# A change to a kernel

A Trainium2 kernel in raw Bass. Each change is traced through the code before it is run; then its result is given, and at the end why.

## The inputs

From the reference program:

~~~python
D_MODEL = 2048
BATCH = 1
SEQ = 256
DEPTH = 1
MIX_WIDTH = D_MODEL
HEAD_DIM = 128
ATTN_WIDTH = MIX_WIDTH // 2
ATTN_HEADS = ATTN_WIDTH // HEAD_DIM
POOL_WIDTH = MIX_WIDTH - ATTN_WIDTH
POOL_WINDOWS = (2, 4, 8, 16)
POOL_GROUPS = len(POOL_WINDOWS)
POOL_GROUP_WIDTH = POOL_WIDTH // POOL_GROUPS
IN_WIDTH = 3 * ATTN_WIDTH + POOL_WIDTH
MOBA_BLOCK = 256
MOBA_TOPK = 3
Q_CHUNK = 64
REL_BUCKETS = 32
REL_MAX_DIST = 1024
D_FF = 256 * ((8 * D_MODEL // 3 + 255) // 256)
CONV_WIDTH = 3
EPS = 1e-6
NEG = -1e30
DEPTH_2 = 2
N_META = 16
GRID_W = 64
EPS_2 = 1e-5
N_EVEN = (DEPTH_2 + 1) // 2
N_ODD = DEPTH_2 // 2
SSD_HEAD_DIM = 64
SSD_WIDTH = D_MODEL
SSD_HEADS = SSD_WIDTH // SSD_HEAD_DIM
SSD_GROUPS = 8
SSD_STATE = 128
SSD_GN = SSD_GROUPS * SSD_STATE
SSD_CONV = 5
SSD_CONV_CH = SSD_WIDTH + 2 * SSD_GN
CHUNK = 128
CONV_WIDTH_2 = D_MODEL
CONV_KERNEL = 31
IN_E = sum(IN_E_SIZES)
OUT_E = SSD_WIDTH + CONV_WIDTH_2
NA_HEAD_DIM = 64
NA_WIDTH = D_MODEL
NA_KH = 8
NA_KW = 16
def setup_inputs(seed=0):
    out = dict(first_inputs(seed))
    for name, value in second_inputs(seed + 1).items():
        if name != "x":
            out[name + "_2"] = value
    return out
def setup_inputs(seed=0):
    import zlib
    import numpy as np
    out = dict(_drawn_inputs(seed))
    spreads = {}
    factors = {'attn_norm_g': 3.832,
     'q_norm_g': 8.0,
     'k_norm_g': 8.0,
     'ffn_norm_g': 3.633,
     'conv_b': 7.642,
     'e_norm_g_2': 3.909,
     'e_conv_b_2': 3.938,
     'e_ssd_norm_g_2': 6.029,
     'e_dw_b_2': 8.0,
     'e_ln_g_2': 8.0,
     'e_ln_b_2': 8.0,
     'o_norm_g_2': 8.0,
     'o_rpb_2': 8.0,
     'final_norm_g_2': 22.183,
     'e_D_2': 64.0}
    for name, (base, spread) in spreads.items():
        noise = np.random.default_rng([zlib.crc32(name.encode()), seed]).standard_normal(out[name].shape)
        drawn = base * np.exp(spread * noise) if base else spread * noise
        out[name] = __import__('jax').numpy.asarray(drawn.astype(out[name].dtype))
    for name, factor in factors.items():
        out[name] = (out[name] * factor).astype(out[name].dtype)
    return out
~~~

## The kernel

This version passes the check below. Parts that the changes do not touch are left out, as marked.

~~~python
from contextlib import ExitStack
import concourse.bass as bass
import numpy as np
from concourse import mybir
P = 128
D = 2048
KT = D // P
META = 16
SEQ = 256
TOK = META + SEQ
HEADS = 8
FF = 5632
# ... lines 13 to 18 stand in the diff
NPAIR = 16
TAPS = 31
BK = (P, P, TOK - 2 * P)
NK, NR, NC, NS = 176, 88, 40, 44
# ... lines 23 to 30 left out
ADD, SUB, MUL, MAX = ALU.add, ALU.subtract, ALU.mult, ALU.max
PHASES = {
    "pin": (4, 4, 2), "qkv": (4, 12, 6), "mix": (8, 4, 2), "up": (44, 4, 2), "down": (8, 12, 2),
    "dt": (1, 4, 1), "xbc": (1, 8, 4), "ssd": (3, 24, 12), "ssd6": (1, 12, 6), "ssd7": (1, 4, 2), "glu": (8, 12, 6), "outa": (4, 8, 4),
    "outb": (8, 4, 2), "na": (16, 8, 4), "naout": (8, 4, 2),
}
def first(phase, what):
    n = 0
    for name, shape in PHASES.items():
        if name == phase:
            return n
        n += shape[0] * shape[what]
    raise KeyError(phase)
# ... lines 44 to 58 left out
class Slot:
    def __init__(self, phase, i, j, k, pair, add):
        self.phase, self.i, self.j, self.k, self.pair, self.add = phase, i, j, k, pair, add
    def at(self, per, extra):
        n = per * self.add + extra
        return self.pair * (2 * per) + n if not isinstance(self.pair, int) else 2 * per * self.pair + n
# ... lines 65 to 69 left out
def program(nc, io):
    ctx = ExitStack()
    with ctx:
        base = 16512
        arena = [base]
        def at(name, cols, dtype=F32, offset=None):
            size = 2 if dtype == BF16 else 4
            shape, n = [P, cols], cols * size
            if offset is None:
                offset = arena[0]
# ... lines 80 to 87 stand in the diff
        LINES = 3 * 16
        th, tl = xhl[:, LINES:LINES + KT * SEQ], xhl[:, LINES + KT * SEQ:LINES + 2 * KT * SEQ]
        Y = arena[0]
        Y2 = Y + FT * SEQ * 4
        arena[0] = Y2 + FT * SEQ * 4 + 256
        vec = at("vec", NVEC)
# ... lines 94 to 120 stand in the diff
        qk = at("qk", 512, F32, b + 12288)
        qkn = at("qkn", 512, F32, b + 14336)
        sqq = at("sqq", 512, F32, b + 16384)
# ... lines 124 to 127 left out
        xsq = [at(f"xsq{n}", 8 * TOK, F32, (Y, Y2)[n]) for n in range(2)]
        sc = at("sc", 384, F32, U)
        pts = at("pts", 384, F32, U + 1536)
        sm = at("sm", 8, F32, U + 3072)
        yah = at("yah", KT * TOK, F32R, Y)
        yal = at("yal", KT * TOK, F32R, Y + 17408)
        zb = at("zb", KT * TOK, F32, Y + 34816)
        uc = at("uc", KT * TOK, F32, Y + 52224)
        ybh = at("ybh", KT * TOK, F32R, Y + 52224)
        ybl = at("ybl", KT * TOK, F32R, Y + 34816)
        w = Y + 69632
        s0 = Y + 34816
# ... lines 140 to 151 left out
        pad5 = [at(f"pad5{n}", TOK + 4, F32, (s0 + 51712, s0 + 52832, s0 + 54016, U + 2624)[n]) for n in range(4)]
        ea = at("ea", 8, F32, s0 + 53952)
        acs = at("acs", TOK, F32, U)
        dtr = at("dtr", 3 * 64, F32, U + 1088)
        acsr = at("acsr", 3 * 64, F32, U + 1088 + 768)
        za = [nv, nt]
# ... lines 158 to 161 left out
        u31 = at("u31", TOK + 30, F32, w + 5440)
        lsum = at("lsum", TOK, F32, w + 6656)
        lacc = at("lacc", TOK, F32, w + 8832)
# ... lines 165 to 172 stand in the diff
        qt = at("qt", SEQ, F32, n0 + 6144)
        kt_ = at("kt", 4 * 72, F32, n0 + 7168)
        nvt = at("nvt", 2 * NK, F32, n0 + 1536)
# ... lines 176 to 183 left out
        result = at("result", KT * SEQ, F32, n0 + 20480)
# ... lines 185 to 196 left out
        def sem(name):
            if name not in sems:
                sems[name] = ctx.enter_context(nc.semaphore(name))
            return sems[name]
        for s_ in range(RING):
            sem(f"raw_in{s_}")
        def chunk(phase, i, j):
            return i * PHASES[phase][1] + (first(phase, 1) + j)
        def turn(phase, i, j):
            return i * (PHASES[phase][1] // RING) + (first(phase, 1) + j) // RING
        def tile(phase, i, k):
            return i * PHASES[phase][2] + (first(phase, 2) + k)
        def pbank(phase, k):
            return bank[(first(phase, 2) + k) % 2]
        def wait_chunk_done(eng, phase, i, j):
# ... lines 212 to 217 stand in the diff
                self.begin()
            def begin(self, i=0, per=0, start=0):
                self.i, self.per, self.start, self.k = i, per, start, 0
# ... lines 221 to 231 left out
            def end(self, n=1):
                assert self.per in (0, self.k), f"{self.k} steps, not {self.per}"
                self.base += n * self.k
                self.begin()
        def tok(t, k, i, per, off, n, wide=TOK):
            if isinstance(i, int):
                o = (per * i + k) * wide + off
                return t[:, o:o + n]
            return t[:, bass.ds(i * (per * wide) + (k * wide + off), n)]
        def vcol(name, k=0, i=0, per=0, rows=P):
            o = VECS[name][0] + k
            if isinstance(i, int):
                return vec[0:rows, o + per * i:o + per * i + 1]
            return vec[0:rows, bass.ds(i * per + o, 1)]
        def ncol(t, k, i, per, rows=P):
            if isinstance(i, int):
                return t[0:rows, k + per * i:k + per * i + 1]
            return t[0:rows, bass.ds(i * per + k, 1)]
# ... lines 250 to 254 left out
        def _(sp):
            def load(phase, i, j, weights, tiles, k, off, width):
                s = j % RING
                sp.wait_ge(sem("lo_done"), chunk(phase, i, j) + 1)
                n = i * tiles + k
                src = weights[n] if isinstance(n, int) else \
                    weights[bass.ds(n, 1), :, :].rearrange("a p n -> p (a n)")
                sp.dma_start(raw[s][:, 0:width], src[:, off:off + width]).then_inc(sem(f"raw_in{s}"), 16)
            def stream(phase, weights, tiles, per_tile, width=CW, first_tile=0, between=()):
                n, chunks, _ = PHASES[phase]
                def body(i):
                    for j in range(chunks):
                        c = j % per_tile
                        wide = min(width, weights.shape[2] - c * width)
                        load(phase, i, j, weights, tiles, first_tile + j // per_tile, c * width, wide)
                if n == 1:
                    body(0)
                else:
                    from_ = 0
                    for to_, row in between:
                        with sp.Fori(from_, to_) as i:
                            body(i)
                        rpb_row(row)
                        from_ = to_
                    with sp.Fori(from_, n) as i:
                        body(i)
            def pin_load(n):
                tile_, half = (n % 4, n // 4) if n < 8 else (n // 2, n % 2)
                load("pin", n // 4, n % 4, io["w_p"], 2, tile_ - n // 4 * 2, half * CW, CW)
            def x_load(q):
                part = slice(XPARTS[q] * TOK, XPARTS[q + 1] * TOK)
                sp.dma_start(x[:, part], io["x_tok"][:, part]).then_inc(sem(f"x_in{q}"), 16)
            sp.dma_start(raw[0][:, 0:2 * P], io["w_p"][0][:, 0:2 * P]).then_inc(sem("raw_first"), 16)
            x_load(1)
            sp.dma_start(raw[0][:, 2 * P:CW], io["w_p"][0][:, 2 * P:CW]).then_inc(sem("raw_in0"), 16)
# ... lines 290 to 294 left out
            sp.dma_start(onehot[0:33, :], io["c_onehot"][0:33, :]).then_inc(sem("onehot_in"), 16)
            for n in range(4, 10):
                pin_load(n)
            sp.dma_start(ident[:, :], io["c_ident"]).then_inc(sem("consts_in"), 16)
            sp.dma_start(corr[:, :], io["c_corr"]).then_inc(sem("consts_in"), 16)
            for n in range(10, 16):
                pin_load(n)
            for n in range(4):
                for j in range(12):
                    load("qkv", n, j, io["w_qkv"], 6, j // 2, (j % 2) * CW, CW)
                if n == 0:
                    sp.dma_start(vec[:, NFIRST:NVEC], io["vecs"][:, NFIRST:NVEC]).then_inc(sem("vec_in2"), 16)
                if n == 1:
                    for m in range(2):
# ... lines 309 to 315 stand in the diff
            with sp.Fori(2, 8) as i:
                for j in range(4):
                    load("mix", i, j, io["w_mix"], 2, j // 2, (j % 2) * CW, CW)
            def rpb_row(n):
                src = bass.AP(tensor=io["rpb"].tensor, offset=(4 + n) * P,
                              ap=[[15 * P, 2 * NPAIR], [0, 64], [1, P]])
                sp.dma_start(nrows[:, n].rearrange("h (q n) -> h q n", q=64),
                             src).then_inc(sem("nrows_out"), 16)
            rpb_row(0)
            stream("up", io["w_up"], 2, 2, between=((11, 1), (22, 2), (33, 3)))
            rpb_row(4)
            stream("down", io["w_down"], 2, 6)
            stream("dt", io["w_dt"], 1, 4, 512)
            stream("xbc", io["w_ssm"], 0, 2)
            stream("ssd", io["w_ssm"], 12, 2, first_tile=4)
            stream("ssd6", io["w_ssm"], 0, 2, first_tile=40)
            stream("ssd7", io["w_ssm"], 0, 2, first_tile=46)
            rpb_row(5)
# ... lines 334 to 339 stand in the diff
                for j in range(4):
                    load("na", i, j, io["w_na"], 4, j // 2, (j % 2) * CW, CW)
                sp.wait_ge(sem("chunk_done"), chunk("na", 0, 0) + RING)
                sp.wait_ge(sem("btr_free"), i * 2 + 2)
                for h in range(2):
                    for r in range(4):
                        rows = nrows[bass.ds(i * 2 + h, 1), 3 - r:7 - r, 55:55 + 32 * (P - 1)]
                        rows = rows.rearrange("a r (c n) -> c (a r) n", n=P - 1)[:, :, 0:48]
                        sp.dma_start(btr[32 * r:32 * r + 32, 192 * h:192 * h + 192].rearrange(
                            "c (r n) -> c r n", r=4), rows).then_inc(sem("btr_in"), 16)
                for j in range(4, 8):
                    load("na", i, j, io["w_na"], 4, j // 2, (j % 2) * CW, CW)
            for n, (tile_, half) in enumerate(((0, 0), (1, 0), (2, 0), (0, 1), (1, 1), (2, 1), (3, 0), (3, 1))):
                load("naout", n // 4, n % 4, io["w_naout"], 0, tile_, half * CW, CW)
            with sp.Fori(2, 8) as i:
                for j in range(4):
                    load("naout", i, j, io["w_naout"], 2, j // 2, (j % 2) * CW, CW)
            for n, (lo_, hi_) in enumerate(STORES):
                sp.wait_ge(sem("result_ready"), n + 1)
                o = slice(lo_ * SEQ, hi_ * SEQ)
                sp.dma_start(io["out"][:, o], result[:, o]).then_inc(sem("stored"), 16)
            sp.wait_ge(sem("stored"), 16 * len(STORES))
        @block.gpsimd
        def _(pool):
# ... lines 364 to 378 left out
            G.dma_start(bt[:, :, 0:P], bass.AP(tensor=brows.tensor, offset=255, ap=[
                [HEADS * 384 - 1, P], [384, HEADS], [1, P]])).then_inc(sem("btab_in"), 16)
            G.dma_start(bt[:, :, P:384], bass.AP(tensor=brows.tensor, offset=127, ap=[
# ... lines 382 to 392 left out
            def mixed(g, src, shift):
                w_ = 2 << g
                edge = p3(src, 2 * g, 2 * g + 2, META, 2 * META, shift)
                gch.link(G.tensor_tensor(
                    edge, edge, corr[:, META * g:META * g + META].unsqueeze(1).to_broadcast([P, 2, META]), MUL))
# ... lines 398 to 402 left out
                for n in (2 * g, 2 * g + 1):
                    mean_, p_ = p3(src, n, n + 1, META, TOK, shift), p3(praw, n, n + 1, META, TOK)
                    behind_chunk()
                    ins = G.tensor_tensor(p_, mean_, p_, SUB)
# ... lines 407 to 409 left out
            pool.wait_ge(sem("bank_free"), tile("pin", 3, 1) + 3)
# ... lines 411 to 423 left out
            def clamp(g, k):
# ... lines 425 to 427 left out
                for h in range(2):
                    for n, (rows, o, w_) in enumerate(SEGS):
                        c, t0 = n * 64 + 4 * g + 2 * k + h, h * TOK + FROM[0][n]
                        ins = G.tensor_scalar(ef[k][0:rows, h * DW + o:h * DW + o + w_], bc[2 * k][0:rows, t0:t0 + w_],
                                              acsr[0:rows, c:c + 1], 0.0, SUB, ALU.min)
# ... lines 433 to 461 left out
                        pool.wait_ge(sem("folded"), 2 * g + k + 1)
                        decay_rows(g + 1, 2 * k + 1)
# ... lines 464 to 471 stand in the diff
                    split("glu", i, j)
            with pool.Fori(0, 4) as i:
                for j in range(8):
                    split("outa", i, j)
# ... lines 476 to 482 stand in the diff
            for h in range(2):
                for b_ in range(2):
                    ins = G.memset(by_row(btm, (2 * h + b_) * NK, (0, NC)[b_], 4), 0.0)
            ins.then_inc(sem("meta_ready"), 1)
            pool.wait_ge(sem("meta_ready"), 1)
            with pool.Fori(0, NPAIR) as i:
                pool.wait_ge(sem("btr_in"), i * 128 + 128)
                pool.wait_ge(sem("btm_free"), i + 1)
                for h in range(2):
                    raw_ = btr[:, 192 * h:192 * h + 192].rearrange("p (r n) -> p r n", r=4)
                    for b_ in range(2):
                        m_ = cmask[:, 4 * NC * b_:4 * NC * (b_ + 1)].rearrange("p (r n) -> p r n", r=4)
                        from_ = raw_[:, :, (8, 0)[b_]:(8, 0)[b_] + NC]
                        ins = G.tensor_tensor(by_row(btm, (2 * h + b_) * NK, (4, 0)[b_], NC), from_, m_, ADD)
                    ins.then_inc(sem("btr_free"), 1)
        @block.scalar
        def _(act):
# ... lines 500 to 503 left out
            act.dma_start(vec[:, 0:NFIRST], io["vecs"][:, 0:NFIRST]).then_inc(sem("vec_in"), 16)
            act.dma_start(x[:, 0:XPARTS[1] * TOK], io["x_tok"][:, 0:XPARTS[1] * TOK]).then_inc(sem("x_in0"), 16)
            EXP_LN, SILU, EXP_TANH, SIGMOID = 6, 18, 0, 2
            table(EXP_LN)
            A = nc.scalar
            ch = Chain(act, "act_steps")
            def split(phase, i, j, lead=LEAD):
# ... lines 511 to 517 stand in the diff
                A.activation(tok(result, k, i, 2, 0, SEQ, SEQ), tok(x, k, i, 2, META, SEQ), ACT.Identity,
                             scale=vcol("g_final", k, i, 2)).then_inc(sem("gained"), 1)
            def square(src, k, n):
                act.wait_ge(sem("acc_done"), n + 1)
                A.activation(sq[:, k * TOK:k * TOK + TOK], src, ACT.Square).then_inc(sem("sq_done"), 1)
            def norm(n, from_=0):
# ... lines 524 to 526 left out
                A.activation(nt[:, from_:TOK], bank[2][:, from_:TOK], ACT.Ln, scale=1.0 / D,
                             bias=eps[:, e:e + 1]).then_inc(sem("ln_done"), 1)
                act.wait_ge(sem("ln_done"), n + 1)
                A.activation(nt[:, from_:TOK], nt[:, from_:TOK], ACT.Exp, scale=-0.5).then_inc(sem("r0_ready"), 1)
            def gate(out, src, func, ready, scale=1.0):
                A.activation(out, src, func, scale=scale).then_inc(sem(ready), 1)
            def residual(phase, ph):
                def body(i, last=False, begun=False):
                    for j in range(PHASES[phase][1]):
                        if not (last and j >= PHASES[phase][1] - LEAD) and not (begun and j == 0):
                            split(phase, i, j)
                        half = PHASES[phase][1] // 2
                        if j % half == half - 1:
                            k = j // half
                            evacuated(phase, i, k)
                            square(tok(x, k, i, 2, 0, TOK), k, i * 2 + (16 * ph + k))
                            if phase == "naout":
                                gained(i, k)
                if phase == "naout":
                    with act.Fori(2, 7) as i:
                        body(i)
                    body(7, last=True)
                elif phase == "down":
                    body(0, begun=True)
                    with act.Fori(1, 7) as i:
                        body(i)
                    table(EXP_LN)
                    body(7)
                else:
                    with act.Fori(2 if phase == "mix" else 0, 8) as i:
                        body(i)
# ... lines 558 to 564 stand in the diff
                    A.activation(th[:, n * SEQ:n * SEQ + SEQ], x[:, n * TOK + META:n * TOK + TOK], ACT.Identity,
                                 scale=vcol("g_attn", n)).then_inc(sem("xh_ready"), 1)
            def squares(q):
                m = 4 * (q % 2) * TOK
# ... lines 569 to 579 stand in the diff
                first_hi(j)
            scaled_hi(3)
            scaled_hi(4)
# ... lines 583 to 593 left out
            def probs(h):
                act.wait_ge(sem("sc_ready"), h)
                A.activation(sc[:, 0:P], sc[:, 0:P], ACT.Exp, bias=sm[:, 0:1],
                             accum_out=sm[:, 2:3])
                A.activation(sc[:, P:384], sc[:, P:384], ACT.Exp, bias=sm[:, 1:2],
                             accum_out=sm[:, 3:4]).then_inc(sem("exp_done"), 1)
            def probs_out(h):
                act.wait_ge(sem("pt_done"), h)
                A.copy(pts[:, :], bank[5][:, 0:384]).then_inc(sem("pts_ready"), 1)
            def rsqrt(h):
                act.wait_ge(sem("vq_ready"), h)
                ch.link(A.activation(nq[:, :], vq[:, :], ACT.Ln))
                A.activation(nq[:, :], nq[:, :], ACT.Exp, scale=-0.5).then_inc(sem("r0q"), 1)
            def pool_hi(g):
                act.wait_ge(sem("pool_mm"), g + 1)
                for half in range(2):
                    n = 2 * g + half
                    ins = A.activation(fh[:, (8 + n) * SEQ:(9 + n) * SEQ],
# ... lines 612 to 614 left out
            def qkv(i, before=True, pooled=False):
                for j in range(12):
# ... lines 617 to 621 left out
                    if jj == 4:
                        evacuated("qkv", i, 3 * m + 1)
                        A.activation(sqq[:, :], qk[:, :], ACT.Square).then_inc(sem("sqq_ready"), 1)
# ... lines 625 to 632 left out
            with act.Fori(2, 4) as i:
# ... lines 634 to 638 left out
            with act.Fori(1, 3) as i:
# ... lines 640 to 693 left out
            A.activation(dtb[0:64, :], dta[0:64, :], ACT.Exp, scale=-1.0).then_inc(sem("dt_exp"), 1)
# ... lines 695 to 857 left out
            def nprobs(i, m):
                act.wait_ge(sem("nsc_ready"), i * 4 + (m - 3))
                A.activation(nsc[m][:, :], nsc[m][:, :], ACT.Exp, bias=nst[:, m:m + 1],
                             accum_out=nst[:, 4 + m:5 + m]).then_inc(sem("nexp_done"), 1)
            def nprobs_out(i, h):
                act.wait_ge(sem("npt_done"), i * 2 + (h - 1))
                A.copy(nps[h][0:NR, :], bank[3 + 2 * h][0:NR, :]).then_inc(sem("nps_ready"), 1)
            def nvalues_in(i):
                act.wait_ge(sem("nvt_done"), i)
                A.copy(nvr[0:NR, :], bank[2][0:NR, :]).then_inc(sem("nvr_ready"), 1)
# ... lines 868 to 884 left out
            with act.Fori(1, NPAIR) as i:
                na(i, True)
            split("naout", 0, 0)
            nvalues_in(NPAIR)
            split("naout", 0, 1)
# ... lines 890 to 892 left out
            split("naout", 0, 2)
            nprobs_out(NPAIR, 0)
            nprobs_out(NPAIR, 1)
            split("naout", 0, 3)
            for n in range(4):
                split("naout", 1, n)
                evacuated("naout", n // 2, n % 2)
                square(tok(x, n % 2, n // 2, 2, 0, TOK), n % 2, 16 * 5 + n)
                gained(n // 2, n % 2)
            residual("naout", 5)
            norm(6, META)
        @block.tensor
        def _(pe):
            T = nc.tensor
            pe.sem_inc(sem("chunk_done"), RING)
            def by_lines(ap):
                if ap.shape[-1] != TOK:
                    return ap
                return bass.AP(tensor=ap.tensor, offset=ap.offset, ap=[ap.ap[0], [4, 4], [16, TOK // 16], [1, 4]])
            def product(phase, i, j, k, mh, ml, kts, width, off, n, start, stop, to=None, done=True):
                if start and phase not in ("pin", "mix", "outa", "naout"):
                    pe.wait_ge(sem("bank_free"), tile(phase, i, k) + 1)
                wait_lo(pe, phase, i, j)
                s, pb_ = j % RING, to if to else pbank(phase, k)
# ... lines 917 to 923 stand in the diff
                    T.matmul(to_, wh, xl_, start=False, stop=False)
                    ins = T.matmul(to_, wl, xh_, start=False, stop=last)
                if done:
                    ins.then_inc(sem("chunk_done"), 1)
            def ktiles(j, per=2, total=16, size=8):
                return range(j % per * size, min(total, (j % per + 1) * size))
            def stream_x(phase, i, j, off=0, n=TOK):
                product(phase, i, j, j // 2, xh, xl, ktiles(j), TOK, off, n, j % 2 == 0, j % 2 == 1)
            def stream_t(phase, i, j):
                product(phase, i, j, j // 2, th, tl, ktiles(j), SEQ, 0, SEQ, j % 2 == 0, j % 2 == 1)
            def norm(n, cols=TOK):
                T.matmul(bank[2][:, 0:cols], ones[:, :], acc[:, 0:cols], start=True,
# ... lines 936 to 939 left out
            def pin_product(j, n, kts, done=True):
                product("pin", j // 4, j % 4, n % 2, th, tl, kts, SEQ, 0, SEQ, kts[0] == 0, kts[-1] == 15,
                        pin_bank[n], done)
            pe.wait_ge(sem("lo_first"), 1)
# ... lines 944 to 950 stand in the diff
                    T.matmul(bank[0][:, 0:SEQ], wl, th[:, o:o + SEQ], start=False, stop=False)
                else:
                    pin_product(0, 0, (kt,), kt == 7)
            for n in range(1, 4):
                pin_product(n, n, range(8))
            for kt in range(8, 16):
                pe.wait_ge(sem("xs_ready"), kt + 1)
                pin_product(4, 0, (kt,), kt == 15)
# ... lines 959 to 967 left out
            for n in range(4, 8):
                if n >= 6:
                    pe.wait_ge(sem("bank_free"), n - 3)
                for j in (2 * n, 2 * n + 1):
                    pin_product(j, n, ktiles(j))
# ... lines 973 to 990 left out
            def turn_values(h, i, k):
                pe.wait_ge(sem("bank_free"), tile("qkv", i, k) + 3)
# ... lines 993 to 1033 left out
            pe.wait_ge(sem("bank_free"), tile("mix", 0, 0) + 1)
            mixing(0, 0, range(8, 16), start=True)
            turn_values(8, 3, 5)
            pe.wait_ge(sem("bank_free"), tile("mix", 0, 1) + 1)
# ... lines 1038 to 1052 left out
            for j in range(4):
                if j % 2 == 0:
                    pe.wait_ge(sem("bank_free"), tile("mix", 2, j // 2) - 1)
                product("mix", 2, j, j // 2, fh, fl, ktiles(j), SEQ, 0, SEQ, j % 2 == 0, j % 2 == 1)
            with pe.Fori(3, 8) as i:
                for j in range(4):
                    if j % 2 == 0:
                        pe.wait_ge(sem("bank_free"), tile("mix", i, j // 2) + 1)
# ... lines 1061 to 1078 left out
            def down(i, again=False):
                for j in range(12):
                    kts = ktiles(j, 6, FT)
                    pe.wait_ge(sem("f_ready"), kts[-1] + 1)
# ... lines 1083 to 1189 left out
            def outa(i, begin=False, spread=False):
                for j in range(8):
                    k = j // 2
                    if j % 2 == 0:
                        if not begin:
                            pe.wait_ge(sem("bank_free"), tile("outa", i, k) - 1)
                        elif k < 2:
                            pe.wait_ge(sem("bank_free"), tile("outa", i, k) + 1)
                    product("outa", i, j, k, yah, yal, ktiles(j), TOK, 0, TOK, j % 2 == 0, j % 2 == 1,
                            four[k])
# ... lines 1200 to 1203 left out
                    if spread and j == 3:
# ... lines 1205 to 1207 left out
            outa(0, True)
            outa(1, spread=True)
            with pe.Fori(2, 4) as i:
                outa(i)
            with pe.Fori(0, 8) as i:
                for j in range(4):
                    pe.wait_ge(sem("yb_ready"), 8 + 8 * (j % 2))
                    product("outb", i, j, j // 2, ybh, ybl, ktiles(j), TOK, 0, TOK, j % 2 == 0,
                            j % 2 == 1)
            def nscores(i):
                pe.wait_ge(sem("bank_free"), tile("na", i, 0) + 2)
# ... lines 1219 to 1264 left out
                        nturn(i)
            na(0, False)
            na(1, True, False)
# ... lines 1268 to 1274 stand in the diff
            projecting(0, 0, range(8), start=True)
            nvalues(NPAIR, 1)
            nscores(NPAIR)
            nvturn()
            pe.wait_ge(sem("bank_free"), tile("naout", 0, 1) + 1)
# ... lines 1280 to 1290 left out
                projecting(3 + n, n, (15,), stop=True)
            projecting(6, 3, range(8), start=True)
            projecting(7, 3, range(8, 16), stop=True)
# ... lines 1294 to 1300 stand in the diff
                for j in range(4):
                    if j % 2 == 0:
                        pe.wait_ge(sem("bank_free"), tile("naout", i, j // 2) + 1)
# ... lines 1304 to 1310 stand in the diff
            restart()
            with pe.Fori(5, 7) as i:
                last_products(i)
# ... lines 1314 to 1318 left out
        def _(dve):
            V = nc.vector
            ch = Chain(dve, "vector_steps")
            dve.sem_inc(sem("lo_done"), RING)
            dve.sem_inc(sem("bank_free"), 2)
            dve.sem_inc(sem("acc_done"), 2)
            dve.sem_inc(sem("ln_acc"), 2)
            dve.sem_inc(sem("btm_free"), 1)
# ... lines 1327 to 1334 stand in the diff
            def scaled(phase, i, j, k, out, r, n=TOK, roff=0):
                wait_chunk_done(dve, phase, i, j)
                freed(phase, i, k, V.tensor_tensor(out, pbank(phase, k)[:, 0:n],
                                                   r[:, roff:roff + n], MUL))
            def both(src, hi_, lo_, gain):
                ch.link(V.tensor_scalar(hi_, src, gain, None, MUL))
                return V.scalar_tensor_tensor(out=lo_, in0=src, scalar=gain, in1=hi_.bitcast(F32),
                                              op0=MUL, op1=SUB)
            def both_of(src, hi_, lo_):
                ch.link(V.tensor_scalar(hi_, src, 1.0, None, MUL))
                return V.tensor_tensor(lo_, src, hi_.bitcast(F32), SUB)
            def add_square(k, n):
                dve.wait_ge(sem("sq_done"), n + 1)
                dve.wait_ge(sem("acc_done"), n + 2)
                V.tensor_tensor(acc[:, :], acc[:, :], sq[:, k * TOK:k * TOK + TOK],
# ... lines 1350 to 1354 left out
            def norm_begin(n, e, from_=0):
                dve.wait_ge(sem("ln_done"), n + 1)
                V.tensor_scalar(nv[:, from_:TOK], bank[2][:, from_:TOK], 1.0 / D, e, MUL,
                                ADD).then_inc(sem("nv_ready"), 1)
            def norm_end(n, out, from_=0):
                dve.wait_ge(sem("nv_ready"), n + 1)
                dve.wait_ge(sem("r0_ready"), n + 1)
                newton(out[:, from_:TOK], nv[:, from_:TOK], nt[:, from_:TOK], acc[:, from_:TOK])
            def norm(n, out, e, from_=0):
                norm_begin(n, e, from_)
                norm_end(n, out, from_)
            V.memset(eps[:, 0:1], EPS1)
            V.memset(eps[:, 1:2], EPS2)
# ... lines 1368 to 1374 stand in the diff
                for n in range(XPARTS[q], XPARTS[q + 1]):
                    o = slice(n * SEQ, n * SEQ + SEQ)
                    dve.wait_ge(sem("xh_ready"), n + 1)
                    V.scalar_tensor_tensor(out=tl[:, o], in0=x[:, n * TOK + META:n * TOK + TOK],
                                           scalar=vcol("g_attn", n), in1=th[:, o].bitcast(F32), op0=MUL,
                                           op1=SUB).then_inc(sem("xs_ready"), 1)
            def pin(n):
                wait_chunk_done(dve, "pin", *((1, n) if n < 4 else (n // 2, n % 2 * 2 + 1)))
# ... lines 1383 to 1394 stand in the diff
            for j in range(1, 4):
                first_lo(j)
            scaled_lo(3)
# ... lines 1398 to 1409 left out
            V.tensor_tensor(acc[:, :], a_[:, 0:TOK], a_[:, TOK:2 * TOK], ADD).then_inc(sem("acc_done"), 16)
# ... lines 1411 to 1414 left out
            norm_end(0, rs[0])
# ... lines 1416 to 1435 left out
            def softmax_in(h):
                dve.wait_ge(sem("scores_done"), h)
                if isinstance(h, int):
                    bias = btab[:, (h - 1) * 384:h * 384]
                else:
                    bias = btab[:, bass.ds(h * 384 - 384, 384)]
# ... lines 1442 to 1452 left out
            def head_out(h):
                dve.wait_ge(sem("pv_done"), h)
                o = slice((h - 1) * SEQ, h * SEQ) if isinstance(h, int) else bass.ds(h * SEQ - SEQ, SEQ)
                both_of(bank[4][:, 0:SEQ], fh[:, o], fl[:, o]).then_inc(sem("y_ready"), 1)
            r0 = rs[0]
# ... lines 1458 to 1513 left out
            with dve.Fori(1, 3) as i:
# ... lines 1515 to 1531 left out
            def residual(phase, ph, off, n, gain=None):
                ch.link(V.memset(acc[:, :], 0.0))
# ... lines 1534 to 1548 left out
                def body(i, last=False, begun=False):
                    half = PHASES[phase][1] // 2
                    for j in range(PHASES[phase][1]):
                        if phase != "outb" and not (last and j >= PHASES[phase][1] - LEAD) and not (begun and j == 0):
                            split(phase, i, j)
                        if last and phase == "naout" and j == 3:
                            landed(i, j, 1, pbank(phase, 1), i)
                        elif j % half == half - 1:
                            finish(i, j, j // half, pbank(phase, j // half), i)
                if phase == "naout":
# ... lines 1559 to 1569 left out
                    with dve.Fori(2, 7) as i:
                        body(i)
                    body(7, last=True)
                elif phase == "mix":
# ... lines 1574 to 1578 left out
                    with dve.Fori(2, 8) as i:
                        ch.begin(i, 2, 2)
                        body(i)
                    ch.end(6)
# ... lines 1583 to 1599 stand in the diff
            split("up", 0, 0)
            norm(1, rs[1], EPS1)
            ch.end()
# ... lines 1603 to 1610 left out
            def up(i, last=False):
                split("up", i, 1)
                scaled("up", i, 1, 0, ug[:, 2:SEQ + 2], rs[1], SEQ, META)
                split("up", i, 2)
                taps(ug, cg, 0, i).then_inc(sem("cg_ready"), 1)
                split("up", i, 3)
                scaled("up", i, 3, 1, uv[:, 2:SEQ + 2], rs[1], SEQ, META)
# ... lines 1618 to 1621 left out
                ch.link(taps(uv, cv, 1, i))
                dve.wait_ge(sem("eg_up"), i + 1)
                ch.link(V.tensor_tensor(cg[:, :], nt[:, 0:SEQ], cv[:, :], MUL))
                both_of(cg[:, :], tok(fh, 0, i, 1, 0, SEQ, SEQ),
# ... lines 1626 to 1628 left out
            with dve.Fori(1, 43) as i:
# ... lines 1630 to 1639 left out
            norm_end(2, rs[0])
            ch.link(V.memset(acc[:, :], 0.0))
            split("dt", 0, 3)
            H = slice(0, 64)
            wait_chunk_done(dve, "dt", 0, 3)
            freed("dt", 0, 0, V.tensor_tensor(dtx[H, :], pbank("dt", 0)[H, 0:TOK], rs[0][H, :], MUL))
# ... lines 1646 to 1650 left out
            def series(first, last):
                for n in range(first, last - 1, -1):
# ... lines 1653 to 1669 left out
            def dt_sums():
                ch.link(V.tensor_tensor_scan(acs[H, :], dta[H, :], dta[H, :], 0.0, ADD, ALU.bypass))
                V.tensor_tensor(acs[32:64, :], dta[32:64, :], acs[32:64, :],
                                SUB).then_inc(sem("acs_ready"), 1)
# ... lines 1674 to 1889 left out
            def difference(n):
                V.tensor_tensor(unit(n), unit(n), mean, SUB).then_inc(sem("ln_diff"), 1)
# ... lines 1892 to 1896 left out
            def added(n):
                i, k = divmod(n, 4)
                wait_chunk_done(dve, "outa", i, 2 * k + 1)
                out, xt = four[k][:, 0:TOK], x[:, n * TOK:n * TOK + TOK]
                ch.link(V.tensor_tensor(out, out, ars[:, :], MUL))
                V.tensor_tensor(xt, xt, out, ADD).then_inc(sem("bank_free"), 1)
# ... lines 1903 to 1906 left out
            def branch(n):
# ... lines 1908 to 1910 left out
                y_, o = lt[n % 2][:, :], slice(n * TOK, n * TOK + TOK)
# ... lines 1912 to 1940 left out
            dve.wait_ge(sem("lo_done"), chunk("na", 0, 0) + (LEAD + RING))
            split("na", 0, 0)
            norm(5, rs[1], EPS2)
            rv, rq = nv, nt
            ch.mark(V.tensor_scalar(rv[:, :], rs[1][:, :], 0.5, None, MUL))
            ch.link(V.tensor_scalar(rq[:, :], rs[1][:, :], 0.125, None, MUL))
# ... lines 1947 to 1969 left out
                return ap.rearrange("p (b r c) -> p r b c", r=4, b=2)
            def pair_out(i, back=0):
# ... lines 1972 to 1978 stand in the diff
                ch.link(V.scalar_tensor_tensor(out=nzs[:, :], in0=nez[:, :], scalar=1.0, in1=nz[:, :],
                                               op0=ADD, op1=MUL))
            r1 = rs[1]
            def view(ap, dims):
                return bass.AP(tensor=ap.tensor, offset=ap.offset, ap=[ap.ap[0]] + dims)
            def keyed(i, j, k, to, r_):
                wait_chunk_done(dve, "na", i, j)
                from_ = pbank("na", k)
                if to is nvt:
                    meta, rows, dims = [[216, 2], [NS, 4], [1, 4]], [[172, 2], [NS, 4], [1, NC]], [[24, 2], [64, 4], [1, NC]]
# ... lines 1989 to 2025 left out
            with dve.Fori(2, NPAIR) as i:
# ... lines 2027 to 2029 left out
            split("naout", 0, 0)
            for m in range(4):
                nsoft_in(NPAIR, m)
            split("naout", 0, 1)
# ... lines 2034 to 2037 left out
            split("naout", 0, 2)
            split("naout", 0, 3)
            pair_out(NPAIR)
            ch.end()
            residual("naout", 5, META, SEQ)
            norm(6, rs[0], EPS2, META)
            ch.end()
            dve.wait_ge(sem("gained"), KT)
# ... lines 2046 to 2063 left out
def _layout(i):
# ... lines 2065 to 2115 left out
    corr = np.concatenate([w / np.minimum(t + 1, w) for w in (2, 4, 8, 16)])
    rpb = np.zeros((2 * NPAIR, 15, P), f)
    rpb[:, :, 48:79] = i["o_rpb_2"][0]
    return {
# ... lines 2120 to 2127 left out
        "c_cmask": np.concatenate([np.tile(np.where(inside[32 * b:32 * b + 32, 24 * b:24 * b + NC], 0, NEG), (4, 4))
# ... lines 2129 to 2131 left out
def kernel(**inputs):
# ... lines 2133 to 2137 left out
    io = {k: nc.dram_tensor(k, a.shape, mybir.dt.from_np(a.dtype), kind="ExternalInput").ap()
          for k, a in arrays.items()}
    io["out"] = nc.dram_tensor("out", (P, KT * SEQ), F32, kind="ExternalOutput").ap()
# ... lines 2141 to 2144 left out
~~~

## The check

Each version is built for the chip and then run in the instruction-level simulator with its race detector on. The run must end, and the outputs must be finite and agree with the reference within bounds. A version can fail by a data race, a semaphore race, a deadlock, NaN or inf, wrong values, a read of memory that it has not written, or a refusal by the build. The simulator fills memory that was never written with NaN and refuses most reads of bytes that still belong to an earlier tile.

## Change 1, to the kernel above

~~~diff
--- before.py
+++ after.py
@@ -13,6 +13,9 @@
 FT = FF // P
 RING = 4
 CW = 8 * P
+LINE = 16
+GROUP = 2 * P + LINE
+WSLOT = 4 * GROUP
 LEAD = 3
 EPS1, EPS2 = 1e-6, 1e-5
 NEG = -1e30
@@ -80,8 +83,11 @@
                 arena[0] += -(-n // 32) * 32
             return nc.alloc_sbuf_tensor_at(name, shape, dtype, offset=offset)
         raw = [at(f"raw{s}", CW) for s in range(RING)]
-        whi = [at(f"whi{s}", CW, F32R) for s in range(RING)]
-        wlo = [at(f"wlo{s}", CW, F32R) for s in range(RING)]
+        rs = [at(f"rs{n}", TOK) for n in range(2)]
+        acc = at("acc", TOK)
+        whi = [at(f"whi{s}", WSLOT, F32R) for s in range(RING)]
+        wlo = [at(f"wlo{s}", WSLOT, F32R) for s in range(RING)]
+        nv = at("nv", TOK)
         x = at("x", KT * TOK)
         xhl = at("xhl", 2 * KT * TOK, F32R)
         xh, xl = xhl[:, 0:KT * TOK], xhl[:, KT * TOK:2 * KT * TOK]
@@ -94,27 +100,24 @@
         ident = at("ident", P)
         ones = at("ones", P)
         tri = at("tri", 2 * DW, BF16)
-        cmask = at("cmask", 4 * 2 * NC)
-        rs = [at(f"rs{n}", TOK) for n in range(2)]
+        S0 = arena[0]
         sq = at("sq", 2 * TOK)
-        acc = at("acc", TOK)
-        nv = at("nv", TOK)
         nt = at("nt", TOK)
-        corr = at("corr", 64)
         eps = at("eps", 2)
         U = arena[0]
         fhl = at("fhl", LINES + 2 * FT * SEQ, F32R, Y)
         fh, fl = fhl[:, LINES:LINES + FT * SEQ], fhl[:, LINES + FT * SEQ:LINES + 2 * FT * SEQ]
         ug = at("ug", SEQ + 2, F32, U)
         uv = at("uv", SEQ + 2, F32, U + 1056)
-        cg = at("cg", SEQ, F32, U + 2112)
-        cv = at("cv", SEQ, F32, U + 3136)
+        cg = at("cg", SEQ, F32, S0)
+        cv = at("cv", SEQ, F32, S0 + TOK * 4)
         a = Y + 16 * SEQ * 4 + LINES * 4
         b = Y2 + 16 * SEQ * 4 + LINES * 4
         praw = at("praw", 8 * TOK, F32, a)
         pa = at("pa", 8 * TOK, F32, a + 8704)
         pb = at("pb", 6 * TOK, F32, a + 2 * 8704)
         poolw = [at("poolw0", 4 * SEQ, F32, a + 23936), at("poolw1", 4 * SEQ, F32, b + 24576)]
+        corr = at("corr", 64, F32, a + 28032)
         btab = at("btab", HEADS * 384, F32, b)
         onehot = at("onehot", 384, F32, a + 8704)
         browt = at("browt", 384, F32, a + 2 * 8704)
@@ -165,8 +168,9 @@
         ars = at("ars", TOK, F32, w + 11008)
         lt = [at(f"lt{n}", TOK, F32, w + 12096 + n * 1088) for n in range(2)]
         lsq = at("lsq", 2 * TOK, F32, w + 15360)
-        ohl = at("ohl", LINES + 2 * KT * SEQ, F32R, Y)
-        oh, ol = ohl[:, LINES:LINES + KT * SEQ], ohl[:, LINES + KT * SEQ:LINES + 2 * KT * SEQ]
+        ohl = at("ohl", 2 * KT * TOK, F32R, Y)
+        oh, ol = ohl[:, 0:KT * TOK], ohl[:, KT * TOK:2 * KT * TOK]
+        cmask = at("cmask", 4 * 2 * NC, F32, w + 17536)
         n0 = Y + 34816
         btr = at("btr", 2 * 192, F32, n0)
         btm = at("btm", 4 * NK, F32, n0 + 3072)
@@ -212,6 +216,20 @@
             eng.wait_ge(sem("chunk_done"), chunk(phase, i, j) + (1 + RING))
         def wait_lo(eng, phase, i, j):
             eng.wait_ge(sem("lo_done"), chunk(phase, i, j) + (1 + RING))
+        def spread(phase, i, j):
+            if isinstance(i, int):
+                return chunk(phase, i, j) >= chunk("dt", 0, 0)
+            return first(phase, 1) >= first("dt", 1)
+        def tiles_of(t, spread_):
+            if spread_:
+                t = t[:, :].rearrange("p (q m) -> p q m", m=GROUP)[:, :, 0:2 * P]
+                return t.rearrange("p q (h n) -> p h q n", n=P)
+            return t[:, LINE:LINE + CW].rearrange("p (h q n) -> p h q n", h=2, n=P)
+        def raw_tiles(t):
+            return t[:, :].rearrange("p (h q n) -> p h q n", h=2, n=P)
+        def wtile(t, r, spread_):
+            o = r % 4 * GROUP + r // 4 * P if spread_ else LINE + r * P
+            return t[:, o:o + P]
         class Chain:
             def __init__(self, eng, name):
                 self.eng, self.sem, self.base = eng, sem(name), 0
@@ -309,7 +327,6 @@
                         sp.dma_start(poolw[m][:, :], io["w_pool"][m]).then_inc(sem("poolw_in"), 16)
                 if n == 2:
                     sp.dma_start(tri[:, :].bitcast(F32), io["c_tri"]).then_inc(sem("mask_in"), 16)
-                    sp.dma_start(cmask[:, :], io["c_cmask"]).then_inc(sem("mask_in"), 16)
             for n, half in enumerate((1, 0)):
                 for j in range(4):
                     load("mix", n, j, io["w_mix"], 0, j, half * CW, CW)
@@ -334,6 +351,8 @@
             stream("glu", io["w_glu"], 6, 2)
             rpb_row(6)
             stream("outa", io["w_outa"], 4, 2)
+            sp.wait_ge(sem("bank_free"), tile("outa", 0, 0))
+            sp.dma_start(cmask[:, :], io["c_cmask"]).then_inc(sem("cmask_in"), 16)
             stream("outb", io["w_outb"], 2, 2)
             sp.wait_ge(sem("nrows_out"), 16 * 7)
             with sp.Fori(0, NPAIR) as i:
@@ -464,8 +483,9 @@
             def split(phase, i, j, lead=LEAD):
                 s = (j + lead) % RING
                 pool.wait_ge(sem("hi_done"), chunk(phase, i, j) + (lead + 1))
-                nc.gpsimd.tensor_tensor(wlo[s][:, :], raw[s][:, :], whi[s][:, :].bitcast(F32),
-                                        SUB).then_inc(sem("lo_done"), 1)
+                wide = spread(phase, i, j + lead)
+                nc.gpsimd.tensor_tensor(tiles_of(wlo[s], wide), raw_tiles(raw[s]),
+                                        tiles_of(whi[s], wide).bitcast(F32), SUB).then_inc(sem("lo_done"), 1)
             pool.wait_ge(sem("lo_done"), chunk("glu", 0, 0) + (LEAD + RING))
             with pool.Fori(0, 8) as i:
                 for j in range(12):
@@ -476,7 +496,7 @@
             with pool.Fori(0, 8) as i:
                 for j in range(4):
                     split("outb", i, j)
-            pool.wait_ge(sem("mask_in"), 32)
+            pool.wait_ge(sem("cmask_in"), 16)
             pool.wait_ge(sem("btr_in"), 128)
             def by_row(t_, o, from_, n):
                 return t_[:, o:o + NK].rearrange("p (r n) -> p r n", r=4)[:, :, from_:from_ + n]
@@ -511,7 +531,10 @@
                 s = (j + lead) % RING
                 act.wait_ge(sem(f"raw_in{s}"), turn(phase, i, j + lead) * 16 + 16)
                 act.wait_ge(sem("chunk_done"), chunk(phase, i, j) + (lead + 1))
-                A.copy(whi[s][:, :], raw[s][:, :]).then_inc(sem("hi_done"), 1)
+                if spread(phase, i, j + lead):
+                    A.copy(tiles_of(whi[s], True), raw_tiles(raw[s])).then_inc(sem("hi_done"), 1)
+                else:
+                    A.copy(whi[s][:, LINE:LINE + CW], raw[s][:, :]).then_inc(sem("hi_done"), 1)
             def evacuated(phase, i, k):
                 act.wait_ge(sem("bank_free"), tile(phase, i, k) + 3)
             def gained(i, k):
@@ -558,7 +581,7 @@
                 ch.end()
             def first_hi(j):
                 act.wait_ge(sem(f"raw_in{j}"), 16)
-                A.copy(whi[j][:, :], raw[j][:, :]).then_inc(sem("hi_done"), 1)
+                A.copy(whi[j][:, LINE:LINE + CW], raw[j][:, :]).then_inc(sem("hi_done"), 1)
             def scaled_hi(q):
                 act.wait_ge(sem(f"x_in{q}"), 16)
                 for n in range(XPARTS[q], XPARTS[q + 1]):
@@ -569,11 +592,11 @@
                 A.activation(xsq[q // 2][:, m:m + 4 * TOK], x[:, 4 * q * TOK:4 * (q + 1) * TOK],
                              ACT.Square).then_inc(sem("sq_done"), 4)
             act.wait_ge(sem("raw_first"), 16)
-            A.copy(whi[0][:, 0:2 * P], raw[0][:, 0:2 * P]).then_inc(sem("hi_first"), 1)
+            A.copy(whi[0][:, LINE:LINE + 2 * P], raw[0][:, 0:2 * P]).then_inc(sem("hi_first"), 1)
             act.wait_ge(sem("vec_in"), 16)
             scaled_hi(0)
             act.wait_ge(sem("raw_in0"), 16)
-            A.copy(whi[0][:, 2 * P:CW], raw[0][:, 2 * P:CW]).then_inc(sem("hi_done"), 1)
+            A.copy(whi[0][:, LINE + 2 * P:LINE + CW], raw[0][:, 2 * P:CW]).then_inc(sem("hi_done"), 1)
             scaled_hi(1)
             scaled_hi(2)
             for j in range(1, 4):
@@ -917,7 +940,8 @@
                 out = pb_[:, 0:n]
                 for n_, kt in enumerate(kts):
                     r, o = kt % (4 if phase == "dt" else 8), kt * width + off
-                    wh, wl = whi[s][:, r * P:r * P + P], wlo[s][:, r * P:r * P + P]
+                    wide = spread(phase, i, j)
+                    wh, wl = wtile(whi[s], r, wide), wtile(wlo[s], r, wide)
                     head, last = start and n_ == 0, stop and n_ == len(kts) - 1
                     to_, xh_, xl_ = (by_lines(a) for a in (out, mh[:, o:o + n], ml[:, o:o + n]))
                     T.matmul(to_, wh, xh_, start=head, stop=False)
@@ -944,7 +968,7 @@
             for kt in range(8):
                 pe.wait_ge(sem("xs_ready"), kt + 1)
                 if kt < 2:
-                    wh, wl = whi[0][:, kt * P:kt * P + P], wlo[0][:, kt * P:kt * P + P]
+                    wh, wl = wtile(whi[0], kt, False), wtile(wlo[0], kt, False)
                     o = kt * SEQ
                     T.matmul(bank[0][:, 0:SEQ], wh, th[:, o:o + SEQ], start=kt == 0, stop=False)
                     T.matmul(bank[0][:, 0:SEQ], wh, tl[:, o:o + SEQ], start=False, stop=False)
@@ -1268,7 +1292,7 @@
             with pe.Fori(2, NPAIR) as i:
                 na(i, True)
             def projecting(n, n_tile, kts, start=False, stop=False, done=True):
-                product("naout", n // 4, n % 4, n_tile % 2, oh, ol, kts, SEQ, 0, SEQ, start, stop,
+                product("naout", n // 4, n % 4, n_tile % 2, oh, ol, kts, TOK, 0, SEQ, start, stop,
                         {2: bank[2], 3: bank[3]}.get(n_tile), done)
             pe.wait_ge(sem("o_ready"), 8)
             pe.wait_ge(sem("bank_free"), tile("naout", 0, 0) + 1)
@@ -1294,7 +1318,7 @@
             for j in range(4):
                 if j % 2 == 0:
                     pe.wait_ge(sem("bank_free"), tile("naout", 2, j // 2) - 1)
-                product("naout", 2, j, j // 2, oh, ol, ktiles(j), SEQ, 0, SEQ, j % 2 == 0, j % 2 == 1)
+                product("naout", 2, j, j // 2, oh, ol, ktiles(j), TOK, 0, SEQ, j % 2 == 0, j % 2 == 1)
                 if j == 0:
                     restart()
             def last_products(i, last=False):
@@ -1304,7 +1328,7 @@
                     if last and j == 3:
                         pe.wait_ge(sem("acc_done"), 2 + 95)
                         T.matmul(bank[2][:, META:TOK], ones[:, :], acc[:, META:TOK], start=True, stop=False)
-                    product("naout", i, j, j // 2, oh, ol, ktiles(j), SEQ, 0, SEQ, j % 2 == 0,
+                    product("naout", i, j, j // 2, oh, ol, ktiles(j), TOK, 0, SEQ, j % 2 == 0,
                             j % 2 == 1)
             with pe.Fori(3, 5) as i:
                 last_products(i)
@@ -1327,8 +1351,12 @@
             def split(phase, i, j, lead=LEAD):
                 s = (j + lead) % RING
                 dve.wait_ge(sem("hi_done"), chunk(phase, i, j) + (lead + 1))
-                V.tensor_tensor(wlo[s][:, :], raw[s][:, :], whi[s][:, :].bitcast(F32),
-                                SUB).then_inc(sem("lo_done"), 1)
+                if spread(phase, i, j + lead):
+                    V.tensor_tensor(tiles_of(wlo[s], True), raw_tiles(raw[s]), tiles_of(whi[s], True).bitcast(F32),
+                                    SUB).then_inc(sem("lo_done"), 1)
+                else:
+                    V.tensor_tensor(wlo[s][:, LINE:LINE + CW], raw[s][:, :], whi[s][:, LINE:LINE + CW].bitcast(F32),
+                                    SUB).then_inc(sem("lo_done"), 1)
             def freed(phase, i, k, ins):
                 ins.then_inc(sem("bank_free"), 1)
                 dve.wait_ge(sem("bank_free"), tile(phase, i, k) + 3)
@@ -1368,7 +1396,7 @@
             V.memset(ones[:, :], 1.0).then_inc(sem("ones_ready"), 1)
             def first_lo(j):
                 dve.wait_ge(sem("hi_done"), j + 1)
-                V.tensor_tensor(wlo[j][:, :], raw[j][:, :], whi[j][:, :].bitcast(F32),
+                V.tensor_tensor(wlo[j][:, LINE:LINE + CW], raw[j][:, :], whi[j][:, LINE:LINE + CW].bitcast(F32),
                                 SUB).then_inc(sem("lo_done"), 1)
             def scaled_lo(q):
                 dve.wait_ge(sem(f"x_in{q}"), 16)
@@ -1383,12 +1411,12 @@
                 freed("pin", n // 2, n % 2, V.tensor_tensor(
                     praw[:, n * TOK + META:n * TOK + TOK], pin_bank[n][:, 0:SEQ], rs[0][:, META:TOK], MUL))
             dve.wait_ge(sem("hi_first"), 1)
-            V.tensor_tensor(wlo[0][:, 0:2 * P], raw[0][:, 0:2 * P], whi[0][:, 0:2 * P].bitcast(F32),
+            V.tensor_tensor(wlo[0][:, LINE:LINE + 2 * P], raw[0][:, 0:2 * P], whi[0][:, LINE:LINE + 2 * P].bitcast(F32),
                             SUB).then_inc(sem("lo_first"), 1)
             dve.wait_ge(sem("vec_in"), 16)
             scaled_lo(0)
             dve.wait_ge(sem("hi_done"), 1)
-            V.tensor_tensor(wlo[0][:, 2 * P:CW], raw[0][:, 2 * P:CW], whi[0][:, 2 * P:CW].bitcast(F32),
+            V.tensor_tensor(wlo[0][:, LINE + 2 * P:LINE + CW], raw[0][:, 2 * P:CW], whi[0][:, LINE + 2 * P:LINE + CW].bitcast(F32),
                             SUB).then_inc(sem("lo_done"), 1)
             scaled_lo(1)
             scaled_lo(2)
@@ -1583,17 +1611,19 @@
                 elif phase == "down":
                     body(0, begun=True)
                     ch.end()
-                    with dve.Fori(1, 8) as i:
+                    with dve.Fori(1, 7) as i:
                         ch.begin(i, 2, 1)
                         body(i)
-                    ch.end(7)
+                    ch.end(6)
+                    body(7)
+                    ch.end()
                 else:
                     with dve.Fori(0, 8) as i:
                         ch.begin(i, 2)
                         body(i)
                     ch.end(8)
             dve.wait_ge(sem("vec_in2"), 16)
-            dve.wait_ge(sem("mask_in"), 32)
+            dve.wait_ge(sem("mask_in"), 16)
             residual("mix", 1, META, SEQ, "g_ffn")
             ch.mark(V.memset(ug[:, 0:2], 0.0))
             ch.link(V.memset(uv[:, 0:2], 0.0))
@@ -1972,7 +2002,7 @@
                 dve.wait_ge(sem("npv_done"), i - back)
                 ch.link(V.tensor_tensor(by_rows(no[:, :]), by_blocks(bank[7][:, 0:SEQ]), by_rows(nzs[:, :]), MUL))
                 n = back + 1
-                o = slice((i - n) * SEQ, (i - n + 1) * SEQ) if isinstance(i, int) else bass.ds(i * SEQ - n * SEQ, SEQ)
+                o = slice((i - n) * TOK, (i - n) * TOK + SEQ) if isinstance(i, int) else bass.ds(i * TOK - n * TOK, SEQ)
                 both_of(no[:, :], oh[:, o], ol[:, o]).then_inc(sem("o_ready"), 1)
             def pair_gate(i):
                 dve.wait_ge(sem("nez_ready"), i)
~~~

### Trace

1. Diff hunks in order.
 - LINE=16, GROUP=272, WSLOT=1088 are added.
 - `whi`/`wlo` grow from 1024 to 1088 columns. `rs`, `acc` and `nv` move ahead of `x`.
 - `cmask` and `corr` leave the arena, and `S0` is named. `cg`/`cv` move to S0 and S0+1088, `corr` to a+28032, `cmask` to w+17536.
 - `ohl` takes TOK stride and has no LINES prefix.
 - `spread`, `tiles_of`, `raw_tiles` and `wtile` are new.
 - The SP load of `cmask` moves behind "outa", on a new semaphore `cmask_in`.
 - The splits on Pool, ACT and DVE and the start-up copies use the new layouts. `product` uses `wtile`, and naout products use width TOK.
 - DVE peels `body(7)` of "down", `mask_in` 32 becomes 16, and `pair_out` uses stride TOK.

2. Weight layout, early form. Chunk 0: ACT writes `whi[0][:, 16:272]`, then 272:1040. DVE writes the same ranges of `wlo[0]`. PE reads `LINE + r*P`, so r=0 gives 16:144, r=1 gives 144:272 and r=7 gives 912:1040. All lie below 1088. The `lo_first` half covers exactly r=0 and 1, which are the tiles read before `lo_done`.

3. Weight layout, spread form. `raw_tiles` puts (h,q,n) at 512h+128q+n, so tile r=4h+q. `tiles_of(…, True)` puts (h,q,n) at 272q+128h+n. `wtile` gives `r % 4 * GROUP + r // 4 * P`. For r=5 (h=1, q=1) both give 400, and for r=7 both give 944, ending at 1072. "dt" uses r=0..3, all h=0, which come from raw columns 0:512, the loaded part; the rest of `raw` is old but was written earlier. The gap columns 256:272 of each group are never read.

4. Operand legality. Each split operand has a partition dim and three free dims, with dim 0 stepping one row. The Trainium skill (DVE scalar operands page) describes the two-tensor form as three 3-D patterns. Does 3-D leave room for three dims behind the partition? The DVE already runs `by_blocks`/`by_rows` operands of pattern `p r b c` in `tensor_tensor`, three free dims on all three operands. The steps 128, 272 and 1 are small. GpSimd operands are all SBUF and all start at partition 0. The bitcast F32R to F32 keeps 4 bytes.

5. Does the writer's layout agree with the reader's at the border? The last "down" chunk is i=7, j=11. Its lookahead j+3=12 gives 84+first+12 = first+96 = `chunk("dt",0,0)`, hence spread. A symbolic i would have answered False there. ACT already ran `Fori(1, 7)` and `body(7)`; DVE now does the same. For i=6, j+3=14 gives 72+14=86, under 96, so False is right in the loop. Body 0 is an int and gives False. PE inside "down" never reaches 96 and reads the early form. From "dt" on, an int compares True and a symbolic phase compares True, the Pool's "glu", "outa" and "outb" included. "up" running ahead into "down" stays False on both sides.

6. Chain after the peel. `begin(i,2,1)` runs trips 1..6, and `ch.end(6)` advances base by 6k with k=2. `body(7)` then counts as body 0 does, from base, and `ch.end()` adds 2. The total is 2+12+2=16, as 2+14 before. `finish` already took the int i=0.

7. Slot reuse across layouts. ACT waits `chunk_done` at chunk+lead+1 before rewriting the slot, so all readers of any byte of the old layout are finished. DVE or Pool waits `hi_done`, which follows that. The layout does not weaken this guard.

8. Name clash: `outa(i, begin=False, spread=False)` on PE shadows `spread`, but only inside `outa`. `product` is a separate closure and finds the function. `wide` is local in each place.

9. `cg`/`cv` over `sq` (S0..S0+2176): cg covers 0:1024, cv 1088:2112. Could an ACT square still be landing? DVE waits `sq_done` for each square, and its last add feeds `acc_done`, on which norm 1 rests, before "up" writes. At the other end, DVE's reads of cg feed `f_ready`, PE's down products follow, then chunk_done, DVE's evacuation, `bank_free`, and only then `square` after `evacuated`. Ordered both ways.

10. `corr`: a=Y+16576, so it occupies Y+44608..44864. `poolw0` ends at a+28032 exactly, `Y2` starts at Y+45056. `pb` ends at a+23936. fh tile 43 later covers it, long after `mixed` has read it. The load comes at start-up over bytes no printed line has written.

11. `cmask`: w=Y+69632, so it holds Y+87168..88448. `lsq` ends at w+17536, its exact start. `pad5[0]` (Y+86528..87632) and `pad5[1]` (Y+87648..88752) overlap it. SP waits `bank_free` at `tile("outa",0,0)`; with the initial 2, all glu tiles except the last two have been evacuated by then, which is past the ssd work. Later, `result` spans Y+55296..71680 and misses it. SP's wait is already near satisfied after the outa loads, so it blocks nothing. Pool waits `cmask_in` 16, one DMA. The omitted ssd and glu lines could name other buffers there.

12. `mask_in` now gets one DMA of 16, and DVE waits 16. Pool's old wait of 32 is replaced. No printed wait of 32 remains.

13. `oh`/`ol`: 2*17408=34816, ending exactly at n0=Y+34816, where `btr` starts. Pair 15 writes columns 4080:4336. PE reads kt*272, 256 wide, so kt=15 gives 4080:4336. `by_lines` leaves a width of 256 alone. Columns 256:272 of each tile are never read.

14. Space: weights +2048, arena −1280 and −256, so U rises by 512. The old printed end at U was cv, U+4160; the new one is `pad5[3]`, U+2624+1104=3728. The highest printed end rises by 80 bytes. Y is 16512+16384+2176+1088+34816+1088+17408+34816=124288, and the Y area ends at 214656. Known tails bring U's end to 222704 plus `vec` and `tri`, whose widths are left out, against 229376. The total cannot be formed.

15. Weighing: layout, peel, counts and aliases agree. The riskiest new access is the `cmask` DMA over the old `pad5` bytes, closed by `sp.wait_ge(sem("bank_free"), tile("outa", 0, 0))` behind the outa loads. The remaining doubt is space and the omitted lines. The forecast is a pass.

Verdict before the run: it passes the check (chance of passing: 80 in 100).

### Result

The version passed the check. It also gave the right result on a Trainium2 chip.

## Why change 1 passed

A near version read memory that it had not written, or went out of bounds:

~~~text
RuntimeError: Attempt to read data for sbuf tensor wlo0_60 (id: 17) accessed memory that's partially uninitialized
~~~

From that version to this one:

~~~diff
--- before.py
+++ after.py
@@ -1612,8 +1612,10 @@
                     body(0, begun=True)
                     ch.end()
-                    with dve.Fori(1, 8) as i:
+                    with dve.Fori(1, 7) as i:
                         ch.begin(i, 2, 1)
                         body(i)
-                    ch.end(7)
+                    ch.end(6)
+                    body(7)
+                    ch.end()
                 else:
                     with dve.Fori(0, 8) as i:
~~~

The place most easily broken is where the two weight layouts meet, at the end of "down". There the splits prepare "dt" chunks three ahead. With a loop variable, `spread` can only compare phases and `return first(phase, 1) >= first("dt", 1)` gives False for "down". With an int it compares the chunk itself.

In the last trip, j=9, 10 and 11 look ahead to 12, 13 and 14, which are 96, 97 and 98 past the phase's first chunk: "dt" chunks 0, 1 and 2. ACT already ran `body(7)` with an int. The DVE now does too, through `with dve.Fori(1, 7) as i:` followed by `body(7)`, so both write the layout that PE reads.

The near version kept `with dve.Fori(1, 8) as i:`. Its DVE wrote `wlo[s][:, LINE:LINE + CW]`, columns 16:1040, for those chunks. For j=9 the slot is (9+3) % 4 = 0. PE reads "dt" tile 0 at columns 0:128 of `wlo[0]`, and no split had written 0:16. That fits "wlo0_60" and "partially uninitialized"; the message does not name the reading instruction, so PE's first "dt" product is the likely one. The deciding rule comes from the code: writer and reader of a chunk must get the same answer from `spread`.

The trace in hindsight. Step 5 decided it: it says a symbolic i "would have answered False there" and that the DVE now peels the trip as ACT does. It has one false count: "The last "down" chunk is i=7, j=11. Its lookahead j+3=12". For j=11 the lookahead is 14, chunk first+98; 12 belongs to j=9. Three chunks cross the border, not one.

Step 4 rested on `by_blocks`/`by_rows`, whose definitions are mostly left out, and printed no Pool case with three free dims. The pass and the chip result settle that such operands are accepted. Step 11 left open what the omitted ssd and glu lines use, and step 14 left the space total open; the result settles both for this version.

To carry over. When a layout is chosen by a test that is coarser for a loop variable than for an int, and splits run chunks ahead, check on each engine that every trip whose lookahead crosses into the new layout is peeled with an int, and that writers and reader agree on each such chunk.
